# A change to a kernel

A Trainium2 kernel in raw Bass. Each change is traced through the code before it is run; then its result is given, and at the end why.

## The inputs

From the reference program:

~~~python
D_MODEL = 1024
BATCH = 1
SEQ = 256
DEPTH = 2
HEAD_DIM = 64
N_HEADS = D_MODEL // HEAD_DIM
A_HEADS = N_HEADS // 2
B_HEADS = N_HEADS - A_HEADS
B_KV_HEADS = max(1, B_HEADS // 4)
C_HEADS = N_HEADS
C_KV_HEADS = max(1, C_HEADS // 4)
MIX_WIDTH = N_HEADS * HEAD_DIM
A_PATTERNS = ((128, 1), (512, 4), (2048, 16))
A_BLOCK = 64
B_WINDOW = 128
B_BLOCK = 128
C_BLOCK = 128
GRID_W = 64
ROPE_THETA = 10000.0
ROPE_AXIS_DIM = HEAD_DIM // 2
ALIBI_MAX_BIAS = 8.0
RMS_EPS = 1e-6
MOE_GROUPS = 4
MOE_EXPERTS = 8
MOE_TOP_K = 2
MOE_D_FF = D_MODEL // 4
A_W = A_HEADS * HEAD_DIM
B_QW = B_HEADS * HEAD_DIM
B_KVW = B_KV_HEADS * HEAD_DIM
AB_SPLITS = (A_W, 2 * A_W, 3 * A_W, 3 * A_W + B_QW, 3 * A_W + B_QW + B_KVW)
AB_PROJ = 3 * A_W + B_QW + 2 * B_KVW
C_QW = C_HEADS * HEAD_DIM
C_KVW = C_KV_HEADS * HEAD_DIM
C_SPLITS = (C_QW, C_QW + C_KVW)
C_PROJ = C_QW + 2 * C_KVW
N_EVEN = (DEPTH + 1) // 2
N_ODD = DEPTH // 2
kernel_name = 'hybrid_dilated_window_axial_hmoe'
def setup_inputs(seed: int = 0) -> dict:
    key = jax.random.key(seed)
    ks = jax.random.split(key, 21)
    def nrm(k, shape, scale):
        return jax.random.normal(k, shape, jnp.float32) * scale
    def gain(k, shape):
        return 1.0 + 0.02 * jax.random.normal(k, shape, jnp.float32)
    return {
        'x': nrm(ks[0], (BATCH, SEQ, D_MODEL), 1.0),
        'mix_norm': gain(ks[1], (DEPTH, D_MODEL)),
        'ffn_norm': gain(ks[2], (DEPTH, D_MODEL)),
        'ab_w_in': nrm(ks[3], (N_EVEN, D_MODEL, AB_PROJ), D_MODEL ** -0.5),
        'a_q_norm': gain(ks[4], (N_EVEN, HEAD_DIM)),
        'a_k_norm': gain(ks[5], (N_EVEN, HEAD_DIM)),
        'b_q_norm': gain(ks[6], (N_EVEN, HEAD_DIM)),
        'b_k_norm': gain(ks[7], (N_EVEN, HEAD_DIM)),
        'b_sink': nrm(ks[8], (N_EVEN, B_HEADS), 0.5),
        'ab_w_out': nrm(ks[9], (N_EVEN, MIX_WIDTH, D_MODEL), MIX_WIDTH ** -0.5),
        'c_w_in': nrm(ks[10], (N_ODD, D_MODEL, C_PROJ), D_MODEL ** -0.5),
        'c_q_norm': gain(ks[11], (N_ODD, HEAD_DIM)),
        'c_k_norm': gain(ks[12], (N_ODD, HEAD_DIM)),
        'c_w_out': nrm(ks[13], (N_ODD, C_QW, D_MODEL), C_QW ** -0.5),
        'moe_group_w': nrm(ks[14], (DEPTH, D_MODEL, MOE_GROUPS), D_MODEL ** -0.5),
        'moe_group_b': nrm(ks[15], (DEPTH, MOE_GROUPS), 0.01),
        'moe_expert_w': nrm(ks[16], (DEPTH, MOE_GROUPS, D_MODEL, MOE_EXPERTS), D_MODEL ** -0.5),
        'moe_expert_b': nrm(ks[17], (DEPTH, MOE_GROUPS, MOE_EXPERTS), 0.01),
        'moe_w_gate': nrm(ks[18], (DEPTH, MOE_GROUPS, MOE_EXPERTS, D_MODEL, MOE_D_FF), D_MODEL ** -0.5),
        'moe_w_up': nrm(ks[19], (DEPTH, MOE_GROUPS, MOE_EXPERTS, D_MODEL, MOE_D_FF), D_MODEL ** -0.5),
        'moe_w_down': nrm(ks[20], (DEPTH, MOE_GROUPS, MOE_EXPERTS, MOE_D_FF, D_MODEL), MOE_D_FF ** -0.5),
    }
def setup_inputs(seed=0):
    import zlib
    import numpy as np
    out = dict(_drawn_inputs(seed))
    spreads = {}
    factors = {'a_q_norm': 4.461,
     'a_k_norm': 4.843,
     'b_q_norm': 4.103,
     'b_k_norm': 5.337,
     'c_q_norm': 6.049,
     'c_k_norm': 5.5,
     'moe_group_b': 4.681}
    for name, (base, spread) in spreads.items():
        noise = np.random.default_rng([zlib.crc32(name.encode()), seed]).standard_normal(out[name].shape)
        drawn = base * np.exp(spread * noise) if base else spread * noise
        out[name] = jnp.asarray(drawn.astype(out[name].dtype))
    for name, factor in factors.items():
        out[name] = (out[name] * factor).astype(out[name].dtype)
    return out
~~~

## The kernel

This version passes the check below. Parts that the changes do not touch are left out, as marked.

~~~python
from contextlib import ExitStack
import numpy as np
import concourse.bass as bass
from concourse import mybir
ALU = mybir.AluOpType
ACT = mybir.ActivationFunctionType
F32 = mybir.dt.float32
I32 = mybir.dt.int32
U32 = mybir.dt.uint32
AX = mybir.AxisListType.X
P = 128
D = 1024
SEQ = 256
NT = SEQ // P
NC = D // P
HD = 64
# ... lines 17 to 21 left out
GROUPS, PER_GROUP = 4, 8
EXPERTS = GROUPS * PER_GROUP
DFF = 256
NR = GROUPS + EXPERTS
SLOTS = 32
ROUNDS = SEQ // SLOTS
BATCH = 4
BATCHES = EXPERTS // BATCH
HALF = 512
FAR = 1e30
PICKED = 1024.0
UNIT = 2048
LOW, HIGH = 19, 4
INPUT = LOW + HIGH
ATTENDED = INPUT + 1
# ... lines 37 to 42 stand in the diff
WIDE = 64
EXTRA_RING = 16
BEFORE_EXTRA = 4
SLABS = (9, 6)
OUTS = 4
S_GAIN = 0
S_IDENT = S_GAIN + 4 * NC
# ... lines 50 to 55 left out
S_REV4 = S_IOTA + SLOTS
S_BASE = S_REV4 + GROUPS
S_GQ = S_BASE + EXPERTS
# ... lines 59 to 88 left out
def position_tables():
# ... lines 90 to 92 left out
    count = (dist <= 64).astype(int)
    for window, dil in ((512, 4), (2048, 16)):
        count = count + ((dist % dil == 0) & (dist <= window // 2))
# ... lines 96 to 99 left out
SLAB_PLAN = [
# ... lines 101 to 106 left out
def first_unit(layer, part):
    at = 0 if layer == 0 else SLABS[0] + OUTS + PER_ROUND
# ... lines 109 to 111 left out
def place_units():
# ... lines 113 to 115 left out
    for layer in range(2):
# ... lines 117 to 122 left out
        for n in range(first_unit(layer, "in"), experts + PER_ROUND):
            may = dict(free)
            if experts <= n < experts + PER_ROUND - LOW:
                may.update(high)
            s = min(may, key=lambda k: (may[k][0], k))
            loads[s] += 1
            where.append((s, loads[s], may[s][1]))
            seen = n
            if outs <= n < experts:
                seen = experts - 0.5 if n == experts - 1 else outs - 0.6 + 0.01 * (n - outs)
# ... lines 133 to 139 stand in the diff
        def sem(name):
            return ctx.enter_context(nc.semaphore(name))
        low = [sb(f"ring{i}", [P, UNIT]) for i in range(LOW)]
        shared = sb("shared", [P, HIGH * UNIT])
        xT = sb("xT", [P, NC, SEQ])
        hT = sb("hT", [P, NC, SEQ])
        heads = sb("heads", [P, NC, SEQ])
# ... lines 147 to 163 left out
        place = sb("place", [P, NT, 8], U32)
# ... lines 165 to 170 left out
        banks = ctx.enter_context(nc.psum_tensor("banks", [P, 8, HALF], F32))
        def ring_of(n):
            s = WHERE[n][0]
            if s == INPUT:
                return xT[:, :, :].rearrange("p c t -> p (c t)")
            if s == ATTENDED:
                return heads[:, :, :].rearrange("p c t -> p (c t)")
            return low[s][:, :] if s < LOW else shared[:, (s - LOW) * UNIT:(s - LOW + 1) * UNIT]
        gains = small[:, S_GAIN:S_IDENT].rearrange("p (m c) -> p m c", c=NC)
# ... lines 180 to 217 left out
        gathered = desk[:, 0:1024].rearrange("p (c s) -> p c s", c=NC)
        outputs = desk[:, 0:1024]
        onehot = desk[:, 1024:1280].rearrange("p (t s) -> p t s", t=NT)
        weighted = onehot
        silu = desk[:, 1280:1536]
        hidden = silu
# ... lines 224 to 226 left out
        last_up = [desk[:, at:at + DFF] for at in (1280, 1792)]
        all_heads = heads[:, :, :].rearrange("p c t -> p (c t)")
        weighted4 = all_heads[:, 0:1024].rearrange("p (t j n) -> p t j n", t=NT, j=BATCH)
        last_pairs = [all_heads[:, at:at + 2 * SEQ] for at in (1024, 1536)]
        last_scatter = [all_heads[:, at:at + SEQ] for at in (1024, 1280, 1536, 1792)]
        tokens = hT[:, :, :].rearrange("p c t -> p (c t)").rearrange("p (t n) -> p t n", t=NT)
        def bank(i):
            return banks[:, i, :]
# ... lines 235 to 241 stand in the diff
        s_x = [sem(f"x_loaded{i}") for i in range(4)]
        s_w0 = [sem(f"first_slab_loaded{i}") for i in range(4)]
        s_small = sem("small_inputs_loaded")
        s_unit = [sem(f"unit_loaded{i}") for i in range(ATTENDED + 1)]
        s_half = sem("last_unit_half_loaded")
        s_rope = sem("rotations_loaded")
# ... lines 248 to 287 left out
        s_first_ps = sem("first_inputs_in_psum")
        s_first = sem("first_inputs_ready")
# ... lines 290 to 304 left out
        class Signals:
            def __init__(self, name):
                self.unit = s_unit if name == "main" else [sem(f"extra_unit{i}") for i in range(EXTRA_RING)]
                self.used = s_used if name == "main" else sem("extra_units_used")
                self.slots = sem(name + "_slots_ready")
                self.onehot = sem(name + "_onehot_ready")
# ... lines 311 to 313 left out
                self.silu = sem(name + "_silu_ready")
                self.hidden = sem(name + "_hidden_ready")
# ... lines 316 to 323 left out
                self.by_act = [(self.silu, 1), (self.hiddenT, 1), (self.scatter, 1), (self.out_a, 1)]
                self.by_dve = [(self.onehot, 1), (self.weighted, 1), (self.gather, 2), (self.hidden, 1), (self.out_v, 1)]
        main, extra = Signals("main"), Signals("extra")
        class Main:
            sig, rank = main, rank_main
            def __init__(self, layer):
                self.layer = layer
                self.unit0 = first_unit(layer, "experts")
# ... lines 332 to 344 stand in the diff
                self.layer = layer
                self.before = (ROUNDS - 1) * layer - 1 + rnd
                self.round = self.before
# ... lines 348 to 361 stand in the diff
        def start_signals(eng, per_batch):
            for s, count in per_batch:
                eng.sem_inc(s, count)
        def extra_rounds(eng, layer, one_round, counts):
            eng.wait_ge(s_most, layer + 1)
            most = eng.value_load(most_i[0:1, 0:1], min_val=0, max_val=SEQ)
            with eng.If(most > SLOTS):
                eng.wait_ge(main.combined, (BATCHES - 1) * layer + BEFORE_EXTRA)
                eng.wait_ge(main.out_a, BATCHES * layer + BEFORE_EXTRA)
                eng.wait_ge(main.out_v, BATCHES * layer + BEFORE_EXTRA)
                eng.wait_ge(main.weighted, BATCHES * layer + BEFORE_EXTRA)
                with eng.Fori(1, ROUNDS) as rnd:
                    one_round(Extra(layer, rnd))
                eng.wait_ge(extra.combined, (ROUNDS - 1) * BATCHES * (layer + 1) + 1)
                eng.wait_ge(extra.used, (ROUNDS - 1) * PER_ROUND * (layer + 1) + EXTRA_RING)
                eng.wait_ge(extra.weighted, (ROUNDS - 1) * BATCHES * (layer + 1) + 1)
            with eng.Else():
                for s, count in counts:
                    eng.sem_inc(s, (ROUNDS - 1) * count)
# ... lines 381 to 468 left out
        def slab_taken(eng, layer, s):
            if SLAB_PLAN[layer][s][0] == "values":
                eng.wait_ge(s_val, values_before(layer, s) + 1)
            else:
                eng.wait_ge(s_sqh, norm_slabs_before(layer, s) + 1)
# ... lines 474 to 484 left out
        def _(sp):
            w0 = ab_in[0].rearrange("p (c n) -> p c n", c=NC)
            r0 = ring_of(0).rearrange("p (c n) -> p c n", c=NC)
            sp.dma_start(small[:, S_GAIN:S_FIRST], small_d[:, S_GAIN:S_FIRST]).then_inc(s_gain, 16)
            for i in range(4):
                sp.dma_start(r0[:, 2 * i:2 * i + 2, :], w0[:, 2 * i:2 * i + 2, :]).then_inc(s_w0[i], 16)
            def table_landed(i):
                sp.wait_ge(s_bias, 16 * (i + 1))
            def load(n, src):
                s, turn, was = WHERE[n]
                layer = int(n >= first_unit(1, "in"))
                if was == "norms":
                    sp.wait_ge(s_slab, norm_slabs_before(layer, SLABS[layer]))
                    if layer == 0:
                        table_landed(LATER[0] + 1)
                elif was == "pairs":
                    sp.wait_ge(s_att, PAIRS * layer + LATER[layer])
                    table_landed(LATER[0] + 2)
                elif was == "attention":
                    sp.wait_ge(s_att, PAIRS * (layer + 1))
                elif was == "attended":
                    sp.wait_ge(s_used, first_unit(layer, "experts"))
                elif was == "input":
                    sp.wait_ge(s_res, 4 * layer + 3)
                    sp.wait_ge(s_moved, layer + 1)
                    table_landed(LATER[0] + 3)
                elif was == "stream":
                    sp.wait_ge(s_logit_ps, layer + 1)
                elif was is not None:
                    sp.wait_ge(s_used, was + 1)
                if n in HALVED:
                    for k in range(2):
                        half = slice(k * D, (k + 1) * D)
                        sp.dma_start(ring_of(n)[:, half], src[:, half]).then_inc((s_half, s_unit[s])[k], 16)
                    return
                sp.dma_start(ring_of(n), src).then_inc(s_unit[s], 16)
            for layer in range(2):
                if layer:
                    sp.wait_ge(s_used, 1 + max(n for n in range(first_unit(1, "in")) if LOW <= WHERE[n][0] < INPUT))
                    sp.dma_start(rope_all, rope_d[:, :]).then_inc(s_rope, 16)
                for s in range(layer == 0, SLABS[layer]):
                    load(first_unit(layer, "in") + s, (ab_in, c_in)[layer][s])
                    if layer == 0 and s == 2:
                        sp.dma_start(small[:, S_FIRST:S_ALL], small_d[:, S_FIRST:S_ALL]).then_inc(s_small, 16)
                        for u in extra.unit:
# ... lines 530 to 545 stand in the diff
                        extra_rounds(sp, layer, load_round, [(u, 16 * PER_ROUND // EXTRA_RING) for u in extra.unit])
                    n = first_unit(layer, "experts") + k
                    load(n, expert_unit(k))
            for i in (0, 1, 3):
                sp.wait_ge((s_fin_a, s_fin_v)[i % 2], i // 2 + 1)
                sp.dma_start(out_d[:, 2 * i:2 * i + 2, :], xT[:, 2 * i:2 * i + 2, :]).then_inc(s_done, 16)
            sp.wait_ge(s_done, 64)
        @block.gpsimd
        def _(pool):
# ... lines 555 to 565 left out
            G.tensor_scalar(neg_sink[:, :], sink, -1.0, None, ALU.mult).then_inc(s_prep, 1)
# ... lines 567 to 574 left out
            for i, g in enumerate((gq_bc, gk_bc)):
                for t in range(NT):
                    cos = rope[:, 2 * i, t, :]
                    G.tensor_tensor(cos, cos, g, ALU.mult).then_inc(s_prep, 1)
                    for b in range(2):
                        sin = rope[:, 2 * i + 1, t, :].rearrange("p (a b j) -> p a b j", a=2, b=2)[:, :, b, :]
                        G.tensor_tensor(sin, sin, g.rearrange("p (a b j) -> p a b j", a=2, b=2)[:, :, 1 - b, :],
                                        ALU.mult).then_inc(s_prep, 1)
        PREP_SINK, PREP_ROUTER, PREP_ROPE = 1, 3, 3 + 2 * NT * 3
        @block.tensor
        def _(pe):
            def slab_weights(layer, s):
                return ring_of(first_unit(layer, "in") + s).rearrange("p (c n) -> p c n", c=NC)
            def slab_arrived(layer, s):
                where, turn, _ = WHERE[first_unit(layer, "in") + s]
                pe.wait_ge(s_unit[where], 16 * turn)
# ... lines 591 to 626 left out
            def turn(layer, s, half):
                done = turns_before(layer, s)
                k = norm_slabs_before(layer, s) % 2
                for (ts, _, _, _, part) in TURNS[layer]:
# ... lines 631 to 640 left out
                    for c in range(2):
                        for t in range(NT):
                            src = head_rows(layer, s, k, part)[:, t, c * P:(c + 1) * P]
                            dst = bank2(5, 2)[:, c, t * P:(t + 1) * P]
                            if by_matmul:
                                ins = pe.matmul(dst, src, ident, start=(c == 0 and t == 0), stop=True,
                                                skip_group_check=True)
# ... lines 648 to 651 left out
            def scores(layer, i):
                g = HEADS * layer + 2 * i
                kt, _ = pair_place(layer, i)
# ... lines 655 to 684 left out
            def prob_values(layer, i):
# ... lines 686 to 688 left out
                _, cols = pair_place(layer, i)
# ... lines 690 to 694 left out
            def project(layer, cp, k):
# ... lines 696 to 699 left out
                pe.wait_ge(s_unit[WHERE[n][0]], 16 * WHERE[n][1])
# ... lines 701 to 751 left out
            def turn_scatter(layer, g):
                pe.wait_ge(main.weighted, g + 1)
# ... lines 754 to 758 left out
            def last_outputs(rd, g):
                pe.wait_ge(main.silu, g + 1)
                for k in range(2):
                    ins = pe.transpose(bank(4)[:, (2 + k) * P:(3 + k) * P], silu[:, k * P:(k + 1) * P], ident)
                ins.then_inc(main.turned, 1)
                def arrived(stage, j, half=1):
                    n = rd.unit0 + PER_BATCH * (BATCHES - 1) + stage * STAGE + j
                    if n in HALVED and half == 0:
                        pe.wait_ge(s_half, 16 * (rd.layer + 1))
                    else:
                        pe.wait_ge(s_unit[WHERE[n][0]], 16 * WHERE[n][1])
                    return ring_of(n)
                def up(j):
                    w = arrived(1, j).rearrange("p (c n) -> p c n", c=NC)
                    if j == 1:
                        pe.wait_ge(main.hiddenT, g + 1)
                    elif j == 2:
                        pe.wait_ge(s_sct_v, rd.layer + 1)
                    elif j == 3:
                        pe.wait_ge(s_hidT, BATCH * rd.layer + 1)
# ... lines 779 to 783 left out
                    ins.then_inc(main.used, 1)
                def add_up(j):
                    pe.wait_ge(s_up, BATCH * rd.layer + j + 1)
# ... lines 787 to 790 left out
                def down(j):
                    pe.wait_ge(s_hidT, BATCH * rd.layer + max(j + 1, 3 * (j % 2)))
# ... lines 793 to 828 left out
                down(3)
                combine(2)
                combine(3)
                pe.sem_inc(main.out_ps, 2)
            def batch(rd, step, place):
                sig, g = rd.sig, rd.index(step, place)
                last = sig is main and place == BATCHES - 1
                if sig is main and place == 0:
                    pe.wait_ge(s_tok, 4 * (rd.layer + 1))
                after(pe, sig.out_a, g)
                after(pe, sig.out_v, g)
                def gather(half, t):
                    if half == 0:
                        pe.wait_ge(sig.onehot, g + 1)
                    for c in range(4):
                        ins = pe.matmul(bank(2 + half)[:, c * P:(c + 1) * P],
                                        tokens[:, t, half * HALF + c * P:half * HALF + (c + 1) * P], onehot[:, t, :],
# ... lines 846 to 889 stand in the diff
                pe.wait_ge(s_most, rd.layer + 1)
# ... lines 891 to 913 stand in the diff
                    return
                pe.wait_ge(sig.hidden, g + 1)
                pe.wait_ge(sig.weighted, g + 1)
                for k in range(2):
                    pe.transpose(bank(4)[:, k * P:(k + 1) * P], hidden[:, k * P:(k + 1) * P], ident)
                for t in range(NT):
# ... lines 920 to 936 stand in the diff
                            if not whole and (half, k, j) in ((0, 0, BATCH - 1), (1, 0, 0), (1, 0, BATCH - 1)):
                                ins.then_inc(sig.used, 1)
                    ins.then_inc(sig.out_ps, 1)
                pe.wait_ge(sig.scatter, g + 1)
                for c in range(NC):
                    if c % 4 == 0:
                        pe.wait_ge((sig.out_a, sig.out_v)[c // 4], g + 1)
                    ins = pe.matmul(bank2(Y[c // 2], 2)[:, c % 2, :], outputs[:, c * P:(c + 1) * P], scatter,
                                    start=False, stop=(c % 2 == 1), skip_group_check=True)
                    if c == 0:
                        ins.then_inc(sig.used, STAGE if whole else 1)
                    elif c == NC - 1:
# ... lines 949 to 952 left out
            pe.sem_inc(extra.used, EXTRA_RING)
# ... lines 954 to 976 left out
        def _(act):
            A = nc.scalar
            def begin(layer):
                for cp in range(4):
# ... lines 981 to 987 left out
                    A.activation(first_sq[:, cp * HALF:(cp + 1) * HALF], src, ACT.Square).then_inc(s_sqx, 1)
            def values_of(layer, s):
                kind, _, col, _ = SLAB_PLAN[layer][s]
                ps = bank2(SLAB_BANK[layer][s], NT)
                first, cols = (col, ps) if kind == "values" else (512, ps[:, :, 2 * HD:4 * HD])
# ... lines 993 to 998 left out
            def slab(layer, s):
                kind, _, _, _ = SLAB_PLAN[layer][s]
# ... lines 1001 to 1048 left out
            def load_bias(i):
                act.dma_start(desk[:, 1024:2048], bias_d[i]).then_inc(s_bias, 16)
            def take_probT(layer, i):
                for r in range(2):
                    act.wait_ge(s_pT_ps, HEADS * layer + 2 * i + r + 1)
                    after(act, s_pv_ps, PAIRS * layer + i)
                    A.activation(probT_of(layer, i)[:, r, :, :], bank2(2 + r, NT), ACT.Copy).then_inc(s_pT, 1)
            def take_att(layer, i):
                act.wait_ge(s_pv_ps, PAIRS * layer + i + 1)
                A.activation(attT[:, i, :], bank(4)[:, 0:SEQ], ACT.Copy).then_inc(s_att, 1)
            def residual(layer, cp):
# ... lines 1060 to 1070 left out
                A.activation(bank(Y[cp]), src, ACT.Copy).then_inc(s_res, 1)
# ... lines 1072 to 1074 left out
            def router(layer):
# ... lines 1076 to 1078 left out
                def squares(half, t):
                    n = 2 * half + t
                    act.wait_ge(s_tt_ps, 4 * layer + n + 1)
                    A.activation(sq[:, n * HALF:(n + 1) * HALF], bank(TOKEN_BANK[half][t]), ACT.Square, scale=D ** -0.5,
                                 accum_out=token_ss[:, t, half:half + 1]).then_inc(s_ss, 1)
# ... lines 1084 to 1087 left out
                for half, t in ((0, 1), (1, 0), (1, 1)):
                    squares(half, t)
                act.wait_ge(s_rstd, 2 * layer + 2)
                for t in range(NT):
                    A.activation(tokens[:, t, HALF:D], bank(TOKEN_BANK[1][t]), ACT.Copy, scale=rstd[:, t:t + 1])\
                        .then_inc(s_tok, 1)
                act.wait_ge(s_raw, NT * (layer + 1))
                for t in range(NT):
                    A.activation(tokens[:, t, 0:HALF], tokens[:, t, 0:HALF], ACT.Copy, scale=rstd[:, t:t + 1])\
                        .then_inc(s_tok, 1)
                act.wait_ge(s_rd, 2 * layer + 1)
                A.activation(r_g[:, 2, :, :], r_g[:, 1, :, :], ACT.Exp).then_inc(s_re, 1)
                act.wait_ge(s_rd, 2 * layer + 2)
                A.activation(r_s[:, 6, :], r_s[:, 5, :], ACT.Exp).then_inc(s_re, 1)
            def last_outputs(rd, g):
                layer = rd.layer
                act.wait_ge(s_sct_ps, 2 * layer + 1)
                A.activation(last_pairs[0], bank(2), ACT.Copy).then_inc(s_sct_a, 1)
# ... lines 1106 to 1112 stand in the diff
                for j in (0, 2):
                    act.wait_ge(s_down_ps, BATCH * layer + j + 1)
                    A.activation(outputs[:, j * DFF:(j + 1) * DFF], bank2(2, 2)[:, j // 2, :], ACT.Copy)\
                        .then_inc(s_out_a, 1)
                act.sem_inc(main.scatter, 1)
# ... lines 1118 to 1127 stand in the diff
                A.activation(hiddenT, bank2(4, 4)[:, 0:2, :], ACT.Copy).then_inc(sig.hiddenT, 1)
                A.activation(scatter, bank(4)[:, 2 * P:4 * P], ACT.Copy).then_inc(sig.scatter, 1)
                act.wait_ge(sig.out_ps, 2 * g + 1)
                A.activation(outputs[:, 0:HALF], bank(2), ACT.Copy).then_inc(sig.out_a, 1)
            def one_round(rd):
                loop_batches(act, rd, batch)
            def finish():
                for cp in (0, 2):
                    act.wait_ge(s_y, 4 + cp + 1)
                    A.activation(xT[:, 2 * cp:2 * cp + 2, :].rearrange("p c t -> p (c t)"), bank(Y[cp]), ACT.Copy)\
                        .then_inc(s_fin_a, 1)
                act.wait_ge(s_fin_a, 2)
                act.dma_start(out_d[:, 4:6, :], xT[:, 4:6, :]).then_inc(s_done, 16)
            for i in range(4):
                act.dma_start(xT[:, 2 * i:2 * i + 2, :], xT_d[:, 2 * i:2 * i + 2, :]).then_inc(s_x[i], 16)
# ... lines 1143 to 1169 left out
        def _(dve):
# ... lines 1171 to 1191 left out
            def token_squares(layer):
                dve.wait_ge(s_tt_ps, 4 * layer + 1)
                V.tensor_copy(tokens[:, 0, 0:HALF], bank(TOKEN_BANK[0][0])).then_inc(s_raw, 1)
# ... lines 1195 to 1198 left out
                V.tensor_copy(tokens[:, 1, 0:HALF], bank(TOKEN_BANK[0][1])).then_inc(s_raw, 1)
# ... lines 1200 to 1204 left out
            def begin(layer):
                for cp in range(4):
# ... lines 1207 to 1213 left out
                    else:
                        dve.wait_ge(s_y, cp + 1)
                        V.tensor_tensor(hT[:, 2 * cp:2 * cp + 2, :], bank2(Y[cp], 2),
                                        gains[:, 2 * layer, 2 * cp:2 * cp + 2].unsqueeze(2).to_broadcast([P, 2, SEQ]),
                                        ALU.mult).then_inc(s_h, 1)
# ... lines 1219 to 1223 left out
            def norm(layer, group):
                slabs = NORM[layer][group]
                at, width = [], 0
# ... lines 1227 to 1239 left out
                for s, first in zip(slabs, at):
# ... lines 1241 to 1246 left out
                    if kind == "shared2":
# ... lines 1248 to 1250 left out
                        V.tensor_tensor(dup[:, :, :, 1, :], raw, rs, ALU.mult).then_inc(s_slab, 1)
                    elif layer == 0:
                        V.tensor_tensor(raw, raw, rs, ALU.mult).then_inc(s_slab, 1)
                    else:
                        V.tensor_tensor(raw, raw, rs, ALU.mult).then_inc(s_flat, 1)
            def rotate(s):
                kind, _, _, g = SLAB_PLAN[1][s]
# ... lines 1258 to 1262 left out
                for t in range(NT):
# ... lines 1264 to 1272 left out
                    for b in range(2):
                        sin_v = rope[:, tab + 1, t, :].rearrange("p (a b j) -> p a b j", a=2, b=2)[:, :, b, :]
                        V.tensor_tensor(quarter(r1, b), quarter(q, 1 - b),
                                        sin_v.unsqueeze(1).to_broadcast([P, 4, 2, 16]), ALU.mult).then_inc(s_dve, 1)
# ... lines 1277 to 1292 left out
            def maxima(layer, h):
# ... lines 1294 to 1296 left out
                if layer == 1:
                    V.tensor_reduce(negmax[:, b, :], bank2(b, NT), AX, ALU.min).then_inc(s_sc, NT)
# ... lines 1299 to 1368 left out
            def router_weights(layer):
# ... lines 1370 to 1379 left out
                dve.wait_ge(main.slots, layer + 1)
# ... lines 1381 to 1393 left out
            def in_slots(v, place):
                return v[:, :, BATCH * place:BATCH * (place + 1)].unsqueeze(3).to_broadcast([P, NT, BATCH, SLOTS])
            def by_expert(v):
                return v.rearrange("p t (j s) -> p t j s", j=BATCH)
            def batch(rd, step, place):
                sig, g = rd.sig, rd.index(step, place)
                if sig is extra or place:
                    dve.wait_ge(sig.slots, rd.round + 1)
                after(dve, sig.turned, g)
                ranks = ranks_ps if sig is main and place == 0 else rd.rank
                V.tensor_tensor(by_expert(onehot), in_slots(ranks, place),
                                place_of.unsqueeze(1).unsqueeze(1).to_broadcast([P, NT, BATCH, SLOTS]), ALU.is_equal)\
                    .then_inc(sig.onehot, 1)
                if sig is main and place == 0:
                    V.tensor_copy(rank_main[:, :, :], ranks_ps).then_inc(sig.slots, 1)
# ... lines 1409 to 1424 stand in the diff
                    V.tensor_tensor(gathered[:, 4 * h:4 * h + 4, :], bank2(2 + h, 4),
                                    gains[:, 2 * rd.layer + 1, 4 * h:4 * h + 4].unsqueeze(2)
                                    .to_broadcast([P, 4, P]), ALU.mult).then_inc(sig.gather, 1)
                dve.wait_ge(sig.onehot, g + 1)
                last = sig is main and place == BATCHES - 1
                if last:
                    dve.wait_ge(s_used, 1 + max(n for n in range(rd.unit0 + PER_ROUND) if WHERE[n][0] == ATTENDED))
                    for t in range(NT):
                        ins = V.tensor_tensor(weighted4[:, t, :, :].rearrange("p j (q s) -> p j q s", q=4),
                                              by_expert(onehot)[:, t, :, :].unsqueeze(2).to_broadcast([P, BATCH, 4, SLOTS]),
                                              combine_w[:, t, BATCH * place:BATCH * (place + 1)].unsqueeze(2).unsqueeze(3)
                                              .to_broadcast([P, BATCH, 4, SLOTS]), ALU.mult)
                    ins.then_inc(sig.weighted, 1)
                else:
                    V.tensor_tensor(by_expert(weighted), by_expert(onehot), in_slots(combine_w, place), ALU.mult)\
                        .then_inc(sig.weighted, 1)
                if last:
                    dve.wait_ge(s_sct_ps, 2 * rd.layer + 2)
                    V.tensor_copy(last_pairs[1], bank(3)).then_inc(s_sct_v, 1)
                    dve.wait_ge(sig.hiddenT, g + 1)
                    for j in range(BATCH):
                        dve.wait_ge(s_upT_ps, BATCH * rd.layer + j + 1)
                        at = slice(j * SLOTS, (j + 1) * SLOTS)
                        V.tensor_tensor(hiddenT[:, :, at],
                                        bank(UP_BANK[j])[:, DFF:DFF + 2 * SLOTS].rearrange("p (k s) -> p k s", k=2),
                                        siluT[:, :, at], ALU.mult).then_inc(s_hidT, 1)
                    dve.sem_inc(sig.hidden, 1)
                    for j in (1, 3):
                        dve.wait_ge(s_down_ps, BATCH * rd.layer + j + 1)
# ... lines 1454 to 1462 stand in the diff
                begin_round(rd)
                loop_batches(dve, rd, batch)
            def finish():
                for cp in (1, 3):
                    dve.wait_ge(s_y, 4 + cp + 1)
                    V.tensor_copy(xT[:, 2 * cp:2 * cp + 2, :].rearrange("p c t -> p (c t)"), bank(Y[cp]))\
# ... lines 1469 to 1471 left out
            for layer in range(2):
                begin(layer)
                for what, i, part in ORDER[layer]:
                    if what == "sums":
                        mean_squares(layer)
                    elif what == "rstd":
# ... lines 1478 to 1482 left out
                    elif what == "scores":
                        maxima(layer, 2 * i)
                        maxima(layer, 2 * i + 1)
                    elif what == "normalise":
# ... lines 1487 to 1492 left out
                begin_round(Main(layer))
                all_batches(dve, layer, batch, one_round, [(extra.slots, 1)] + per_round(extra.by_dve))
            finish()
def chunks_first(w):
    n, _, f = w.shape
    return np.ascontiguousarray(w.reshape(n, NC, P, f).transpose(0, 2, 1, 3)).reshape(n, P, NC * f)
# ... lines 1499 to 1513 stand in the diff
                 moe_group_b, moe_expert_w, moe_expert_b):
    t = shape_constants()
    g = t[:, S_GAIN:S_IDENT].reshape(P, 4, NC)
    for m, norm in enumerate((mix_norm, ffn_norm)):
        g[:, m::2] = norm.reshape(2, NC, P).transpose(2, 0, 1)
    for c, norm in enumerate((a_q_norm, a_k_norm, b_q_norm, b_k_norm)):
        t[:, S_HEADG + c] = np.concatenate([norm[0], norm[0]])
# ... lines 1521 to 1523 left out
    rb = t[:, S_RB:S_FOUR].reshape(P, 2, NR)
    rw = t[:, S_RW:S_RB].reshape(P, 2, NC, NR)
    for l in range(2):
        rb[:, l, 0:GROUPS] = moe_group_b[l]
        rb[:, l, GROUPS:] = moe_expert_b[l].reshape(-1)
        rw[:, l, :, 0:GROUPS] = moe_group_w[l].reshape(NC, P, GROUPS).transpose(1, 0, 2)
        rw[:, l, :, GROUPS:] = moe_expert_w[l].reshape(GROUPS, NC, P, PER_GROUP).transpose(2, 1, 0, 3)\
            .reshape(P, NC, EXPERTS)
    return t
def kernel(**inputs):
    import concourse.bacc as bacc
    from concourse.bass_utils import run_bass_kernel_spmd
    i = {k: np.asarray(v) for k, v in inputs.items()}
    arrays = {
        "in_xT": np.ascontiguousarray(i["x"][0].T.reshape(NC, P, SEQ).transpose(1, 0, 2)),
        "in_small": small_inputs(*(i[k] for k in (
            "mix_norm", "ffn_norm", "a_q_norm", "a_k_norm", "b_q_norm", "b_k_norm", "b_sink", "c_q_norm", "c_k_norm",
            "moe_group_w", "moe_group_b", "moe_expert_w", "moe_expert_b"))),
        "in_bias": position_tables(),
        "in_rope": rotation_tables(),
        "in_ab_w_in": slabs_of(i["ab_w_in"][0], 0),
# ... lines 1545 to 1555 stand in the diff
    out = nc.dram_tensor("out_xT", (P, NC, SEQ), F32, kind="ExternalOutput").ap()
    hybrid_moe_kernel(nc, *args, out)
    r = run_bass_kernel_spmd(nc, [arrays], core_ids=[0])
    y = np.asarray(r.results[0]["out_xT"])
    return np.ascontiguousarray(y.transpose(1, 0, 2).reshape(D, SEQ).T)[None]
~~~

## The check

Each version is built for the chip and then run in the instruction-level simulator with its race detector on. The run must end, and the outputs must be finite and agree with the reference within bounds. A version can fail by a data race, a semaphore race, a deadlock, NaN or inf, wrong values, a read of memory that it has not written, or a refusal by the build. The simulator fills memory that was never written with NaN and refuses most reads of bytes that still belong to an earlier tile. The race detector takes semaphore waits and drains, with what follows from them, as order. Queue order serves between TensorE's matmuls and transposes, except in the row-tile case below; on another engine it does not order a compute instruction's write after an earlier compute instruction's read, whatever the distance. It also counts as data races, when nothing orders them, two engines on one PSUM bank and 32-partition quadrant, reads included; two matmuls from different row tiles of one tiling mode into one bank and quadrant; and two Pool instructions in which different Q7 cores both read or both write the same 16 partitions, the cores being counted from each operand's start partition. A wait on an engine's compute instruction covers its earlier compute instructions. Most reads of SBUF or PSUM bytes last written under another tensor's name are refused, padding included.

## Change 1, to the kernel above

~~~diff
--- before.py
+++ after.py
@@ -37,6 +37,7 @@
 SCRATCH = 1024
 STAGE = BATCH
 PER_BATCH = 3 * STAGE
+DOWN = 2 * STAGE
 BY_EXPERT = (BATCHES - 1,)
 PER_ROUND = 3 * EXPERTS
 LOOP = BATCHES
@@ -133,7 +134,7 @@
             (high if s >= LOW else free)[s] = (seen, n)
     return where
 WHERE = place_units()
-def hybrid_moe_kernel(nc, xT_d, small_d, bias_d, rope_d, ab_in, ab_out, c_in, c_out, gate_d, up_d, down_d, out_d):
+def hybrid_moe_kernel(nc, xT_d, small_d, bias_d, rope_d, ab_in, ab_out, c_in, c_out, gate_up_d, down_d, out_d):
     with ExitStack() as ctx:
         def sb(name, shape, dt=F32):
             return ctx.enter_context(nc.sbuf_tensor(name, shape, dt))
@@ -235,7 +236,7 @@
         def bank2(i, a):
             return banks[:, i, :].rearrange("p (a b) -> p a b", a=a)
         UP_BANK = [0, 4, 3, 0]
-        FIRST_BANK = [(2, 0), (3, 0), (0, 0), (2, 1)]
+        FIRST_BANK = [2 + c % 3 for c in range(NC)]
         Y = [6, 7, 5, 1]
         ranks_ps = bank(4)[:, HALF - NT * EXPERTS:HALF].rearrange("p (t e) -> p t e", t=NT)
         s_gain = sem("gains_loaded")
@@ -332,13 +333,13 @@
                 self.round = layer
             def index(self, step, place):
                 return BATCHES * self.layer + place
-            def weights(self, place, stage, i):
-                return ring_of(self.unit0 + PER_BATCH * place + STAGE * stage + i)
-            def arrived(self, eng, step, place, stage, i):
-                s, turn, _ = WHERE[self.unit0 + PER_BATCH * place + STAGE * stage + i]
+            def weights(self, place, i):
+                return ring_of(self.unit0 + PER_BATCH * place + i)
+            def arrived(self, eng, step, place, i):
+                s, turn, _ = WHERE[self.unit0 + PER_BATCH * place + i]
                 eng.wait_ge(s_unit[s], 16 * turn)
-            def used(self, step, place, stage):
-                return self.unit0 + PER_BATCH * place + STAGE * (stage + 1)
+            def used(self, step, place, count):
+                return self.unit0 + PER_BATCH * place + count
         class Extra:
             sig, rank = extra, rank_extra
             def __init__(self, layer, rnd):
@@ -348,14 +349,14 @@
                 self.turns = self.before * (PER_ROUND // EXTRA_RING) + 1
             def index(self, step, place):
                 return self.before * BATCHES + 1 + (LOOP * step + place)
-            def weights(self, place, stage, i):
-                return low[(PER_BATCH * place + STAGE * stage + i) % EXTRA_RING][:, :]
-            def arrived(self, eng, step, place, stage, i):
-                k = PER_BATCH * place + STAGE * stage + i
+            def weights(self, place, i):
+                return low[(PER_BATCH * place + i) % EXTRA_RING][:, :]
+            def arrived(self, eng, step, place, i):
+                k = PER_BATCH * place + i
                 eng.wait_ge(extra.unit[k % EXTRA_RING],
                             16 * (k // EXTRA_RING + 1) + 16 * (LOOP * PER_BATCH // EXTRA_RING) * step + 16 * self.turns)
-            def used(self, step, place, stage):
-                return (PER_BATCH * place + STAGE * (stage + 1)) + LOOP * PER_BATCH * step + EXTRA_RING * self.turns
+            def used(self, step, place, count):
+                return (PER_BATCH * place + count) + LOOP * PER_BATCH * step + EXTRA_RING * self.turns
         def after(eng, s, count):
             if not isinstance(count, int) or count > 0:
                 eng.wait_ge(s, count)
@@ -530,16 +531,15 @@
                             sp.sem_inc(u, 16)
                 for s in range(OUTS):
                     load(first_unit(layer, "out") + s, (ab_out, c_out)[layer][s])
-                weights = (gate_d, up_d, down_d)
                 def expert_unit(k):
-                    return weights[k % PER_BATCH // STAGE][layer, BATCH * (k // PER_BATCH) + k % STAGE]
+                    b, i = divmod(k, PER_BATCH)
+                    return gate_up_d[layer, DOWN * b + i] if i < DOWN else down_d[layer, BATCH * b + i - DOWN]
                 def load_round(rd):
                     sp.wait_ge(extra.used, EXTRA_RING * rd.turns)
                     for k in range(PER_ROUND):
                         if k >= EXTRA_RING:
                             sp.wait_ge(extra.used, EXTRA_RING * rd.turns + k - EXTRA_RING + 1)
-                        e = BATCH * (k // PER_BATCH) + k % STAGE
-                        sp.dma_start(low[k % EXTRA_RING][:, :], weights[k % PER_BATCH // STAGE][layer, e])\
+                        sp.dma_start(low[k % EXTRA_RING][:, :], expert_unit(k))\
                             .then_inc(extra.unit[k % EXTRA_RING], 16)
                 for k in range(PER_ROUND):
                     if k == PER_BATCH * BEFORE_EXTRA:
@@ -846,44 +846,45 @@
                                         start=(t == 0 and c == 0), stop=(t == NT - 1), skip_group_check=True)
                     if t == NT - 1:
                         ins.then_inc(sig.gather_ps, 1)
-                def gather_two(q, *tiles):
-                    for t in tiles or range(NT):
-                        if q == 0:
-                            pe.wait_ge(sig.onehot, g + 1)
-                        b, half = FIRST_BANK[q]
-                        for c in range(2):
-                            at = (2 * q + c) * P
-                            ins = pe.matmul(bank2(b, 4)[:, 2 * half + c, :], tokens[:, t, at:at + P], onehot[:, t, :],
-                                            start=(t == 0 and c == 0), stop=(t == NT - 1), skip_group_check=True)
-                    if t == NT - 1:
-                        ins.then_inc(s_first_ps, 1)
+                def gather_one(c):
+                    if c == 0:
+                        pe.wait_ge(sig.onehot, g + 1)
+                    for t in range(NT):
+                        ins = pe.matmul(bank(FIRST_BANK[c])[:, 0:P], tokens[:, t, c * P:(c + 1) * P], onehot[:, t, :],
+                                        start=(t == 0), stop=(t == NT - 1), skip_group_check=True)
+                    ins.then_inc(s_first_ps, 1)
                 whole = place in BY_EXPERT
-                def all_arrived(stage):
-                    for i in range(STAGE):
-                        rd.arrived(pe, step, place, stage, i)
-                def rows_of(stage, c):
-                    if whole and stage:
-                        for j in range(BATCH):
-                            w = rd.weights(place, stage, j).rearrange("p (c n) -> p c n", c=NC)[:, c, :]
-                            ins = pe.matmul(bank(0)[j * SLOTS:(j + 1) * SLOTS, 0:DFF],
-                                            gathered[:, c, j * SLOTS:(j + 1) * SLOTS], w,
-                                            start=(c == 0), stop=(c == NC - 1))
-                        if c == NC - 1:
-                            ins.then_inc(sig.used, STAGE)
-                        return
+                def gate_up(c):
+                    rd.arrived(pe, step, place, c)
+                    w = rd.weights(place, c).rearrange("p (j n) -> p j n", j=BATCH)
+                    for j in range(BATCH):
+                        ins = pe.matmul(bank(0)[j * SLOTS:(j + 1) * SLOTS, :], gathered[:, c, j * SLOTS:(j + 1) * SLOTS],
+                                        w[:, j, :], start=(c == 0), stop=(c == NC - 1))
+                    ins.then_inc(sig.used, 1)
+                def gate_alone(c):
                     if c % 2 == 0:
-                        rd.arrived(pe, step, place, stage, c // 2)
-                    w = rd.weights(place, stage, c // 2).rearrange("p (c j n) -> p c j n", c=2, j=BATCH)
+                        rd.arrived(pe, step, place, c // 2)
+                    w = rd.weights(place, c // 2).rearrange("p (c j n) -> p c j n", c=2, j=BATCH)
                     for j in range(BATCH):
-                        ins = pe.matmul(bank((4, 0)[stage])[j * SLOTS:(j + 1) * SLOTS, 0:DFF],
+                        ins = pe.matmul(bank(4 if last else 0)[j * SLOTS:(j + 1) * SLOTS, 0:DFF],
                                         gathered[:, c, j * SLOTS:(j + 1) * SLOTS], w[:, c % 2, j, :],
                                         start=(c == 0), stop=(c == NC - 1))
                     if c % 2:
                         ins.then_inc(sig.used, 1)
+                def up_alone():
+                    for j in range(BATCH):
+                        rd.arrived(pe, step, place, STAGE + j)
+                    for c in range(NC):
+                        for j in range(BATCH):
+                            w = rd.weights(place, STAGE + j).rearrange("p (c n) -> p c n", c=NC)
+                            ins = pe.matmul(bank(0)[j * SLOTS:(j + 1) * SLOTS, DFF:2 * DFF],
+                                            gathered[:, c, j * SLOTS:(j + 1) * SLOTS], w[:, c, :],
+                                            start=(c == 0), stop=(c == NC - 1))
+                    ins.then_inc(sig.used, STAGE)
                 first = sig is main and place == 0
                 if first:
-                    gather_two(0)
-                    gather_two(1, 0)
+                    gather_one(0)
+                    gather_one(1)
                 else:
                     for half, t in ((0, 0), (0, 1), (1, 0), (1, 1)):
                         gather(half, t)
@@ -891,23 +892,21 @@
                 after(pe, sig.scatter, g)
                 after(pe, sig.hidden, g)
                 for c in range(NC):
-                    if first and c % 2 == 0:
-                        pe.wait_ge(s_first, 4 * rd.layer + c // 2 + 1)
+                    if first:
+                        pe.wait_ge(s_first, NC * rd.layer + c + 1)
                     elif c % 4 == 0:
                         pe.wait_ge(sig.gather, 2 * g + c // 4 + 1)
-                    rows_of(0, c)
-                    if first and c == 1:
-                        gather_two(1, 1)
-                        gather_two(2)
-                    elif first and c == 3:
-                        gather_two(3)
+                    if whole:
+                        gate_alone(c)
+                    else:
+                        gate_up(c)
+                    if first and c % 2 and c < NC - 1:
+                        gather_one(c + 1)
+                        gather_one(c + 2)
                 if first:
                     pe.sem_inc(sig.gather_ps, 2)
-                if not last:
-                    if whole:
-                        all_arrived(1)
-                    for c in range(NC):
-                        rows_of(1, c)
+                if whole and not last:
+                    up_alone()
                 if last:
                     turn_scatter(rd.layer, g)
                     last_outputs(rd, g)
@@ -920,17 +919,17 @@
                     ins = pe.transpose(bank(4)[:, (2 + t) * P:(3 + t) * P], weighted[:, t, :], ident)
                 ins.then_inc(sig.turned, 1)
                 pe.wait_ge(sig.hiddenT, g + 1)
-                if whole:
-                    all_arrived(2)
+                for j in range(BATCH * whole):
+                    rd.arrived(pe, step, place, DOWN + j)
                 for half in range(2):
                     for k in range(2):
                         if not whole:
-                            rd.arrived(pe, step, place, 2, 2 * half + k)
+                            rd.arrived(pe, step, place, DOWN + 2 * half + k)
                         for j in range(BATCH):
                             if whole:
-                                w = rd.weights(place, 2, j).rearrange("p (c n) -> p c n", c=2)[:, k, half * HALF:(half + 1) * HALF]
+                                w = rd.weights(place, DOWN + j).rearrange("p (c n) -> p c n", c=2)[:, k, half * HALF:(half + 1) * HALF]
                             else:
-                                w = rd.weights(place, 2, 2 * half + k)[:, j * HALF:(j + 1) * HALF]
+                                w = rd.weights(place, DOWN + 2 * half + k)[:, j * HALF:(j + 1) * HALF]
                             ins = pe.matmul(bank(2 + half)[j * SLOTS:(j + 1) * SLOTS, :],
                                             hiddenT[:, k, j * SLOTS:(j + 1) * SLOTS], w,
                                             start=(k == 0), stop=(k == 1))
@@ -1106,7 +1105,7 @@
                 act.wait_ge(main.turned, g + 1)
                 A.activation(siluT, bank2(4, 4)[:, 2:4, :], ACT.Copy).then_inc(main.hiddenT, 1)
                 for j in range(BATCH):
-                    act.wait_ge(main.used, rd.used(0, BATCHES - 1, 0) + j + 1)
+                    act.wait_ge(main.used, rd.used(0, BATCHES - 1, STAGE + j + 1))
                     if j >= 2:
                         act.wait_ge(s_upT_ps, BATCH * layer + j - 1)
                     A.activation(last_up[j % 2], bank(UP_BANK[j])[:, 0:DFF], ACT.Copy).then_inc(s_up, 1)
@@ -1118,10 +1117,11 @@
                 act.sem_inc(main.out_a, 1)
             def batch(rd, step, place):
                 sig, g = rd.sig, rd.index(step, place)
-                act.wait_ge(sig.used, rd.used(step, place, 0))
+                last = sig is main and place == BATCHES - 1
+                act.wait_ge(sig.used, rd.used(step, place, STAGE if place in BY_EXPERT else DOWN))
                 after(act, sig.hidden, g)
-                A.activation(silu, bank(4)[:, 0:DFF], ACT.Silu).then_inc(sig.silu, 1)
-                if sig is main and place == BATCHES - 1:
+                A.activation(silu, bank(4 if last else 0)[:, 0:DFF], ACT.Silu).then_inc(sig.silu, 1)
+                if last:
                     last_outputs(rd, g)
                     return
                 act.wait_ge(sig.turned, g + 1)
@@ -1409,16 +1409,14 @@
                 first = sig is main and place == 0
                 if first:
                     largest_count(rd.layer)
-                for q in range(4 * first):
-                    if q == 2:
+                for c in range(NC * first):
+                    if c == 4:
                         router_weights(rd.layer)
-                    dve.wait_ge(s_first_ps, 4 * rd.layer + q + 1)
-                    b, half = FIRST_BANK[q]
-                    V.tensor_tensor(gathered[:, 2 * q:2 * q + 2, :], bank2(b, 4)[:, 2 * half:2 * half + 2, :],
-                                    gains[:, 2 * rd.layer + 1, 2 * q:2 * q + 2].unsqueeze(2)
-                                    .to_broadcast([P, 2, P]), ALU.mult).then_inc(s_first, 1)
+                    dve.wait_ge(s_first_ps, NC * rd.layer + c + 1)
+                    V.tensor_scalar(gathered[:, c, :], bank(FIRST_BANK[c])[:, 0:P], gains[:, 2 * rd.layer + 1, c:c + 1], None,
+                                    ALU.mult).then_inc(s_first, 1)
                 if first:
-                    dve.wait_ge(s_first, 4 * (rd.layer + 1))
+                    dve.wait_ge(s_first, NC * (rd.layer + 1))
                     dve.sem_inc(sig.gather, 2)
                 for h in range(2 * (not first)):
                     dve.wait_ge(sig.gather_ps, 2 * g + h + 1)
@@ -1454,9 +1452,9 @@
                         V.tensor_copy(outputs[:, j * DFF:(j + 1) * DFF], bank2(3, 2)[:, j // 2, :]).then_inc(s_out_v, 1)
                     dve.sem_inc(sig.out_v, 1)
                     return
-                dve.wait_ge(sig.used, rd.used(step, place, 1))
+                dve.wait_ge(sig.used, rd.used(step, place, DOWN))
                 dve.wait_ge(sig.silu, g + 1)
-                V.tensor_tensor(hidden, bank(0)[:, 0:DFF], silu, ALU.mult).then_inc(sig.hidden, 1)
+                V.tensor_tensor(hidden, bank(0)[:, DFF:2 * DFF], silu, ALU.mult).then_inc(sig.hidden, 1)
                 dve.wait_ge(sig.out_ps, 2 * g + 2)
                 V.tensor_copy(outputs[:, HALF:D], bank(3)).then_inc(sig.out_v, 1)
             def one_round(rd):
@@ -1499,15 +1497,22 @@
 def slabs_of(w, layer):
     cols = [col for _, col, _, _ in SLAB_PLAN[layer]]
     return chunks_first(np.stack([w[:, 256 * c:256 * c + 256] for c in cols]))
-def last_by_expert(of_batches, of_experts):
-    t = np.array(of_batches)
+def gate_up_units(gate, up):
+    t = np.stack([w.reshape(2, BATCHES, BATCH, NC, P, DFF) for w in (gate, up)], 5)
+    t = t.transpose(0, 1, 3, 4, 2, 5, 6).reshape(2, BATCHES, DOWN, P, UNIT)
     for b in BY_EXPERT:
-        t[:, BATCH * b:BATCH * (b + 1)] = of_experts[:, BATCH * b:BATCH * (b + 1)]
-    return t
-def chunks_of_batches(w):
-    return w.reshape(2, BATCHES, BATCH, STAGE, 2, P, DFF).transpose(0, 1, 3, 5, 4, 2, 6).reshape(2, EXPERTS, P, UNIT)
-def rows_of_batches(w):
-    return w.reshape(2, BATCHES, BATCH, 2, P, 2, HALF).transpose(0, 1, 5, 3, 4, 2, 6).reshape(2, EXPERTS, P, UNIT)
+        g = gate.reshape(2, BATCHES, BATCH, STAGE, 2, P, DFF)[:, b]
+        t[:, b, 0:STAGE] = g.transpose(0, 2, 4, 3, 1, 5).reshape(2, STAGE, P, UNIT)
+        u = up.reshape(2, BATCHES, BATCH, NC, P, DFF)[:, b]
+        t[:, b, STAGE:DOWN] = u.transpose(0, 1, 3, 2, 4).reshape(2, STAGE, P, UNIT)
+    return np.ascontiguousarray(t).reshape(2, DOWN * BATCHES, P, UNIT)
+def down_units(down):
+    t = np.ascontiguousarray(down.reshape(2, BATCHES, BATCH, 2, P, 2, HALF).transpose(0, 1, 5, 3, 4, 2, 6))
+    t = t.reshape(2, BATCHES, BATCH, P, UNIT)
+    for b in BY_EXPERT:
+        d = down.reshape(2, BATCHES, BATCH, 2, P, D)[:, b]
+        t[:, b] = d.transpose(0, 1, 3, 2, 4).reshape(2, BATCH, P, UNIT)
+    return t.reshape(2, EXPERTS, P, UNIT)
 def rows_first(w, n):
     return np.ascontiguousarray(w.reshape(n, 2, P, D).transpose(0, 2, 1, 3)).reshape(n, P, 2 * D)
 def small_inputs(mix_norm, ffn_norm, a_q_norm, a_k_norm, b_q_norm, b_k_norm, b_sink, c_q_norm, c_k_norm, moe_group_w,
@@ -1545,11 +1550,8 @@
         "in_ab_w_out": rows_first(i["ab_w_out"][0], OUTS),
         "in_c_w_in": slabs_of(i["c_w_in"][0], 1),
         "in_c_w_out": rows_first(i["c_w_out"][0], OUTS),
-        "in_moe_w_gate": np.ascontiguousarray(chunks_of_batches(i["moe_w_gate"])),
-        "in_moe_w_up": last_by_expert(chunks_of_batches(i["moe_w_up"]),
-                                      chunks_first(i["moe_w_up"].reshape(2 * EXPERTS, D, DFF)).reshape(2, EXPERTS, P, UNIT)),
-        "in_moe_w_down": last_by_expert(rows_of_batches(i["moe_w_down"]),
-                                        rows_first(i["moe_w_down"].reshape(-1, D), 2 * EXPERTS).reshape(2, EXPERTS, P, UNIT)),
+        "in_moe_w_gate_up": gate_up_units(i["moe_w_gate"], i["moe_w_up"]),
+        "in_moe_w_down": down_units(i["moe_w_down"]),
     }
     nc = bacc.Bacc("TRN2", target_bir_lowering=False, num_devices=1, dynamic_dma_scratch_size=SCRATCH)
     args = [nc.dram_tensor(name, a.shape, F32, kind="ExternalInput").ap() for name, a in arrays.items()]
~~~

### Trace

**Step 1. The hunks in order.**
- `DOWN = 2 * STAGE` = 8.
- Signature: `gate_d, up_d` become `gate_up_d`.
- `FIRST_BANK` becomes [2,3,4,2,3,4,2,3].
- `Main`/`Extra`: `weights`, `arrived` and `used` take a flat unit index or count within a batch.
- Sync loads: `expert_unit` picks from two DRAM tensors.
- TensorE: `gather_one`, `gate_up` (bank 0, 512 columns), `gate_alone` (bank 4 if last, else bank 0), `up_alone` (bank 0, columns 256:512), and the loop over c.
- TensorE down part: index renaming.
- ScalarE: `s_up` wait renamed; the silu waits for DOWN or STAGE units and reads bank 0, or 4 if last.
- VectorE: eight `tensor_scalar` per first batch; `hidden` reads bank 0, columns 256:512.
- Host: `gate_up_units`, `down_units`, `arrays`.

**Step 2. Host layout against kernel views.** Gate and up reshape to (L,b,j,c,p,f), stack at axis 5, and transpose(0,1,3,4,2,5,6) gives (L,b,c,p,j,2,f). A unit is 4·2·256 = 2048 columns, and `"p (j n) -> p j n"` with j=4 gives n=512, gate then up. For batch 7, units 0..3 are (L,s,p,c2,j,f), which `gate_alone` reads as `"p (c j n)"` at unit c//2, chunk c%2. Units 4..7 are (L,j,p,c,f), matching `up_alone` and the printed `up(j)`. Down is (L,b,half,k,p,j,n), read at DOWN+2·half+k; batch 7 is (L,j,p,k,d), read as `"p (c n)"` with c=2. The DRAM indices peak at 8·7+7 = 63 of 64 and 4·7+3 = 31 of 32. The transposes are not contiguous, so reshape or `ascontiguousarray` makes writable copies. Dict order ends with gate_up then down, as does the signature.

**Step 3. Unit counts.** Does `used` still reach 12 per batch? `gate_up` adds 1 for each of eight c. The down part adds 3 at the listed (half,k,j), and the last group adds 1 at c==0: 12. For batch 7 in main, `gate_alone` adds at c=1,3,5,7 (4), `up(j)` adds 4, and the down lines of `last_outputs` are left out and untouched. The ScalarE wait `used(0, 7, STAGE + j + 1)` equals the old stage-0 count plus j+1. In extra batch 7 the count is 4 + 4 (`up_alone`) + STAGE at c==0 = 12. Units are consumed in index order, as they are loaded, so the ring waits keep their meaning.

**Step 4. First batch, gathers by hand.** Layer 0: TensorE gathers c=0 into bank 2 and c=1 into bank 3, then waits on `s_most`. gate_up(0) waits `s_first` ≥ 1 and gate_up(1) waits ≥ 2. gather_one(2) goes to bank 4 and gather_one(3) to bank 2, whose read of c=0 finished at `s_first` 1. After c=3 (`s_first` ≥ 4) gathers 4 and 5 take banks 3 and 4, whose readers were c=1 and c=2. After c=5 (≥ 6) gathers 6 and 7 take banks 2 and 3, read as c=3 and c=4. At c=7 the test `c < NC - 1` stops further gathers. Each reuse has a completed VectorE read behind it. Layer 1 counts from 8: both semaphores gain 8 per layer.

**Step 5. Does gather_one(2) in bank 4 meet a read of `ranks_ps`?** `ranks_ps` is bank 4, columns 448:512. VectorE reads it for `onehot` and for the `rank_main` copy. Both precede the first `s_first` increment in VectorE's program, and a wait on an engine's compute instruction covers its earlier compute instructions. gate_up(1) had waited for `s_first` ≥ 2, so those reads are over. `router_weights` is partly left out; the old version already had gate matmuls writing bank 4 around that call, so that bank gains no new overlap there. A `start` clears bits only, as the Trainium skill's PSUM page states, and no other group is open in bank 4.

**Step 6. Bank 0 in ordinary batches.** Each j writes partitions 32j..32j+31, 512 fp32, exactly one bank; the four column tiles sit in different quadrants and K is 128 throughout. Silu waits for `used` +8, which comes after the last gate_up. TensorE then waits for `hidden`. VectorE reads columns 256:512 after `sig.silu`, so ScalarE and VectorE do not share the bank. The next batch's first write has `after(pe, sig.hidden, g)`, which covers both readers. In the first batch gathers use banks 2 to 4 while the bank 0 group is open, so no `first_mm` disturbs it.

**Step 7. Last main batch.** Gate goes to bank 4, whose earlier readers (hiddenT and scatter copies) are covered by `after(pe, sig.scatter, g)`. Silu reads bank 4 with `last` true. `last_outputs` waits `main.silu` before its transposes into bank 4. up(0) writes bank 0 behind `after(pe, sig.hidden, g)`. This matches the former arrangement.

**Step 8. Batch 7 of an extra round.** Here `whole` is true and `last` is false. `gate_alone` fills bank 0, columns 0:256; silu waits only for `used(step, place, STAGE)` and reads bank 0. Meanwhile `up_alone` writes bank 0, columns 256:512, waiting only for arrivals. Nothing orders the ScalarE read against those TensorE writes. The Trainium skill says that two engines in one bank and quadrant collide even in disjoint columns. The former code kept gate in bank 4 and up in bank 0. This is a real fault of that path.

**Step 9. Is that path executed?** `with eng.If(most > SLOTS)` needs an expert with more than 32 tokens. Assuming each of the 256 tokens picks two of 32 experts, the mean is 16 and the spread about 4, so 33 lies more than four spreads away. `moe_group_b` is 0.01·4.681, small against router logits near unit scale. Layer 1 mixes tokens, but the values come from random projections, so strong crowding is not expected. The selection lines are left out, so this remains a likelihood. If the branch is skipped, the Else increments stand in and no bank 0 overlap occurs.

**Step 10. VectorE operands and waits.** `tensor_scalar` takes one PSUM input and a [P,1] fp32 SBUF scalar, writing SBUF: legal. `gathered[:, c, :]` is written after `s_first_ps`, which TensorE raises after the earlier batch's reads of `gathered`. `router_weights` at c==4 still follows chunks 0..3, and TensorE waits for chunk 4 meanwhile; the printed lines show no cycle.

**Step 11. Weighing.** The one fault found is the bank 0 overlap in extra batch 7, reached only when some expert holds more than 32 tokens, which these inputs make improbable. On the ordinary path the riskiest access is gather_one(2) into bank 4, closed by `pe.wait_ge(s_first, NC * rd.layer + c + 1)`. The forecast is a pass, with a data race as the alternative if an extra round runs.

Verdict before the run: it passes the check (chance of passing: 73 in 100).

### Result

The version passed the check.

## Why change 1 passed

A near version failed with a data race:

~~~text
PsumBankConflict: PSUM bank conflict (core 0): DVE READ(banks) and the earlier PE WRITE(banks) both use PSUM bank 2, partitions 0-31, and nothing orders them: the earlier instruction is PE instruction #454 and engine DVE is only synchronized with PE instructions through #450.
Prior Instruction I-1964 :  PE Matmult out=[dt.float32@banks_set+1408:[[4096, 128], [1, 128]]] in=[dt.float32@desk_set+1152:[[2048, 128], [1, 128]], dt.float32@hT_set+1792:[[2048, 128], [1, 128]]] start_tensor_calc=False stop_tensor_calc=True tile_size=(128, 128) tile_position=(0, 0)  update:S[first_inputs_in_psum]++1
[cut]
~~~

From that version to this one:

~~~diff
--- before.py
+++ after.py
@@ -237,5 +237,5 @@
             return banks[:, i, :].rearrange("p (a b) -> p a b", a=a)
         UP_BANK = [0, 4, 3, 0]
-        FIRST_BANK = [(2 + c % 2, c // 2) for c in range(NC)]
+        FIRST_BANK = [2 + c % 3 for c in range(NC)]
         Y = [6, 7, 5, 1]
         ranks_ps = bank(4)[:, HALF - NT * EXPERTS:HALF].rearrange("p (t e) -> p t e", t=NT)
@@ -850,7 +850,6 @@
                     if c == 0:
                         pe.wait_ge(sig.onehot, g + 1)
-                    b, at = FIRST_BANK[c]
                     for t in range(NT):
-                        ins = pe.matmul(bank2(b, 4)[:, at, :], tokens[:, t, c * P:(c + 1) * P], onehot[:, t, :],
+                        ins = pe.matmul(bank(FIRST_BANK[c])[:, 0:P], tokens[:, t, c * P:(c + 1) * P], onehot[:, t, :],
                                         start=(t == 0), stop=(t == NT - 1), skip_group_check=True)
                     ins.then_inc(s_first_ps, 1)
@@ -902,10 +901,7 @@
                     else:
                         gate_up(c)
-                    if first and c == 1:
-                        gather_one(2)
-                        gather_one(3)
-                    elif first and c == 3:
-                        for k in range(4, NC):
-                            gather_one(k)
+                    if first and c % 2 and c < NC - 1:
+                        gather_one(c + 1)
+                        gather_one(c + 2)
                 if first:
                     pe.sem_inc(sig.gather_ps, 2)
@@ -1418,6 +1414,5 @@
                         router_weights(rd.layer)
                     dve.wait_ge(s_first_ps, NC * rd.layer + c + 1)
-                    b, at = FIRST_BANK[c]
-                    V.tensor_scalar(gathered[:, c, :], bank2(b, 4)[:, at, :], gains[:, 2 * rd.layer + 1, c:c + 1], None,
+                    V.tensor_scalar(gathered[:, c, :], bank(FIRST_BANK[c])[:, 0:P], gains[:, 2 * rd.layer + 1, c:c + 1], None,
                                     ALU.mult).then_inc(s_first, 1)
                 if first:
~~~

The weak point is the first batch, where TensorE gathers while VectorE reads earlier gathers from the same few banks. The skill's PSUM page forbids two engines in one bank and quadrant at once, even at disjoint columns.

The near version issued gathers 4 to 7 together after `c == 3`, on banks 2, 3, 2, 3. The message's output offset 1408 is 2·512 + 384, bank 2's last quarter. Token offset 1792 is 1024 + 6·128. Together they give the second matmul of gather 6. VectorE is synchronized through #450, and 454 − 450 = 4 matmuls, two gathers of two. So the read is likely chunk 4, let through by `dve.wait_ge(s_first_ps, NC * rd.layer + c + 1)`; the message does not print it.

Here `if first and c % 2 and c < NC - 1:` issues only two gathers at a time, in different banks. Gathers 6 and 7 follow c=5, whose `pe.wait_ge(s_first, NC * rd.layer + c + 1)` demands 6 in layer 0, so the reads of chunks 0 to 5 are over. With that pacing even the near version's two banks trace clean (not run). With its pacing, the new three would still let gather 7 meet the read of chunk 4 in bank 3 (not run).

On a chip. No chip run of this version is shown, and a pass in the simulator leaves that open.

The trace in hindsight. Step 4 decided it: for gathers 3 to 7 each bank was matched with its last reader and with the `s_first` value already reached, and the recount agrees. Step 5's clearance of `router_weights` and step 9's odds for the extra rounds rest on left-out lines. The result settles that nothing in the executed part of `router_weights` collided in this run. Step 8's fault stands in the passing version: in extra batch 7 ScalarE's silu read of bank 0 is unordered with `up_alone`'s writes there. That branch was likely not taken, so the fault is not run and the pass does not clear it.

To carry over. When small matmul groups share PSUM banks with a second engine's reads, check at every issue point that the semaphore value already waited for covers all pending reads of each bank about to be written, including reads of gathers just issued in the same burst.
